# A change to a kernel

A Trainium2 kernel in raw Bass. Each change is traced through the code before it is run; then its result is given, and at the end why.

## The inputs

From the reference program:

~~~python
D_MODEL = 1024
BATCH = 1
SEQ = 256
DEPTH = 2
N_MIXERS = 2
N_A_LAYERS = (DEPTH + 1) // 2
N_B_LAYERS = DEPTH // 2
S5_WIDTH = D_MODEL // 2
S5_GROUP = 16
S5_GROUPS = S5_WIDTH // S5_GROUP
S5_STATE = 64
DT_MIN = 0.001
DT_MAX = 0.1
SB_HEAD_DIM = 64
SB_HEADS = D_MODEL // SB_HEAD_DIM
Q_BLOCK = 128
D_FF = 7 * D_MODEL // 2
N_EXPERTS = 8
TOP_K = 2
NORM_EPS = 1e-6
kernel_name = "hybrid_s5_stickbreaking_moe_sandwich_adaln"
_drawn_inputs = setup_inputs
def setup_inputs(seed: int = 0) -> dict:
    key = jax.random.key(seed)
    ks = jax.random.split(key, 24)
    f32 = jnp.float32
    def nrm(k, shape, std):
        return std * jax.random.normal(k, shape, f32)
    d, w, g, p, hh = D_MODEL, S5_WIDTH, S5_GROUPS, S5_STATE, S5_GROUP
    return {
        "x": nrm(ks[0], (BATCH, SEQ, d), 1.0),
        "c": nrm(ks[1], (BATCH, d), 1.0),
        "ada_w": nrm(ks[2], (DEPTH, d, 6 * d), d ** -0.5),
        "ada_b": nrm(ks[3], (DEPTH, 6 * d), 0.02),
        "norm_g": 1.0 + nrm(ks[4], (DEPTH, 4, d), 0.02),
        "s5_w_in": nrm(ks[5], (N_A_LAYERS, d, w), d ** -0.5),
        "s5_lambda_re": -0.5 + nrm(ks[6], (N_A_LAYERS, g, p), 0.01),
        "s5_lambda_im": math.pi * jnp.arange(p, dtype=f32) + nrm(ks[7], (N_A_LAYERS, g, p), 0.01),
        "s5_b_re": nrm(ks[8], (N_A_LAYERS, g, p, hh), (2.0 * hh) ** -0.5),
        "s5_b_im": nrm(ks[9], (N_A_LAYERS, g, p, hh), (2.0 * hh) ** -0.5),
        "s5_c_re": nrm(ks[10], (N_A_LAYERS, g, hh, p), 0.5 ** 0.5),
        "s5_c_im": nrm(ks[11], (N_A_LAYERS, g, hh, p), 0.5 ** 0.5),
        "s5_d": nrm(ks[12], (N_A_LAYERS, g, hh), 1.0),
        "s5_log_step": jax.random.uniform(ks[13], (N_A_LAYERS, g), f32,
                                          math.log(DT_MIN), math.log(DT_MAX)),
        "s5_w_out": nrm(ks[14], (N_A_LAYERS, w, 2 * d), w ** -0.5),
        "sb_w_qkv": nrm(ks[15], (N_B_LAYERS, d, 3 * d), d ** -0.5),
        "sb_w_out": nrm(ks[16], (N_B_LAYERS, d, d), d ** -0.5),
        "ffn_w_gate_up": nrm(ks[17], (N_A_LAYERS, d, 2 * D_FF), d ** -0.5),
        "ffn_w_down": nrm(ks[18], (N_A_LAYERS, D_FF, d), D_FF ** -0.5),
        "moe_w_router": nrm(ks[19], (N_B_LAYERS, d, N_EXPERTS), d ** -0.5),
        "moe_b_router": nrm(ks[20], (N_B_LAYERS, N_EXPERTS), 0.01),
        "moe_w_gate_up": nrm(ks[21], (N_B_LAYERS, N_EXPERTS, d, 2 * D_FF), d ** -0.5),
        "moe_w_down": nrm(ks[22], (N_B_LAYERS, N_EXPERTS, D_FF, d), D_FF ** -0.5),
    }
def setup_inputs(seed=0):
    import zlib
    import numpy as np
    out = dict(_drawn_inputs(seed))
    spreads = {}
    factors = {}
    for name, (base, spread) in spreads.items():
        noise = np.random.default_rng([zlib.crc32(name.encode()), seed]).standard_normal(out[name].shape)
        drawn = base * np.exp(spread * noise) if base else spread * noise
        out[name] = __import__('jax').numpy.asarray(drawn.astype(out[name].dtype))
    for name, factor in factors.items():
        out[name] = (out[name] * factor).astype(out[name].dtype)
    return out
~~~

## The kernel

This version passes the check below. Parts that the changes do not touch are left out, as marked.

~~~python
import math
from contextlib import ExitStack
import concourse.bass as bass
from concourse import mybir
F32 = mybir.dt.float32
F32R = mybir.dt.float32r
I32 = mybir.dt.int32
U32 = mybir.dt.uint32
ALU = mybir.AluOpType
ACT = mybir.ActivationFunctionType
AX = mybir.AxisListType
P = 128
D = 1024
KD = D // P
SEQ = 256
TT = SEQ // P
# ... lines 17 to 21 left out
NT = NBLK * TPB
HEADS = 16
DH = 64
FF = 7 * D // 2
FB = FF // 512
NE = 8
# ... lines 28 to 31 left out
RING = 7
# ... lines 33 to 37 left out
G_BANK, U_BANK, T_BANK, S_BANK, Y_BANK = 0, 1, 2, 3, 4
TAIL = 32
# ... lines 40 to 42 left out
PAIRS = NE // 2
W2 = 64
# ... lines 45 to 73 left out
CHUNK = 4
# ... lines 75 to 80 left out
def program(nc, x, c, ada_w, ada_b, norm_g, s5_w_in, s5_lambda_re, s5_lambda_im, s5_b_re, s5_b_im,
# ... lines 82 to 84 left out
    with ctx:
        def sb(name, shape, dt=F32):
            return ctx.enter_context(nc.sbuf_tensor(name, shape, dt))
        def sem(name):
            return ctx.enter_context(nc.semaphore(name))
        ps = ctx.enter_context(nc.psum_tensor("ps", [P, 8, 512], F32))
        x_sb = sb("x_sb", [P, TT, D])
        hn = sb("hn", [P, TT, D])
# ... lines 93 to 103 left out
        scale_c = sb("scale_c", [P, 4, KD])
# ... lines 105 to 108 left out
        cnt_i = sb("cnt_i", [1, 5, NE], I32)
        turn_i = sb("turn_i", [1, NE + 2], I32)
# ... lines 111 to 114 left out
        with ExitStack() as second:
            def sb2(name, shape):
                return second.enter_context(nc.sbuf_tensor(name, shape, F32))
# ... lines 118 to 179 left out
        aT = pl(2, 4, P)
        xe, xt = pl(KD, P), pl(KD, TAIL)
        a_sb, at_sb = pl(512), pl(P)
        atT = pl(2, 4, TAIL)
        sg, sgt = pl(512), pl(P)
        ysb = pl(2, D)
        scT = pl(2, SEQ)
        g1 = pl(TT, SEQ)
# ... lines 188 to 193 left out
        slots = pl(3, SEQ)
        xe2 = a_sb.rearrange("p (k n) -> p k n", n=W2)
        sg2 = c32[:, :, :].rearrange("p a b -> p (a b)")
        aT2 = tri[:, :].rearrange("p (j n) -> p j n", n=W2)
        gw_flat, ysb_flat = gw.rearrange("p a b -> p (a b)"), ysb.rearrange("p a b -> p (a b)")
        scT2 = gw_flat[:, 0:SEQ]
        g2 = gw_flat[:, SEQ:SEQ + TT * W2].rearrange("p (t n) -> p t n", n=W2)
        gw2 = ysb_flat[:, 0:TT * 3 * P].rearrange("p (t n) -> p t n", n=3 * P)
        ysb4 = ysb_flat.rearrange("p (a n) -> p a n", n=512)
        landed = [sem(f"landed{i}") for i in range(RING)]
        used = [sem(f"used{i}") for i in range(RING)]
# ... lines 205 to 238 left out
        weighted_done, xe_dve = sem("weighted_done"), sem("xe_dve")
        pick_done, onehot_done, xe_ps, xe_act, st_ps, st_done = (
            sem("pick_done"), sem("onehot_done"), sem("xe_ps"), sem("xe_act"), sem("st_ps"), sem("st_done"))
        ysb_act, ysb_dve, sc_ps, sc_done = sem("ysb_act"), sem("ysb_dve"), sem("sc_ps"), sem("sc_done")
        m_silu, m_act, m_tr, m_aT = sem("m_silu"), sem("m_act"), sem("m_tr"), sem("m_aT")
        t_gate, t_up, t_down, t_silu, t_act, t_tr, t_aT = (
            sem("t_gate"), sem("t_up"), sem("t_down"), sem("t_silu"), sem("t_act"), sem("t_tr"), sem("t_aT"))
# ... lines 246 to 268 left out
        def shift_col(s, k):
            layer, r = MODS_OF[s]
            return modc[:, layer, r + k // 4, k % 4:k % 4 + 1]
# ... lines 272 to 280 left out
        def gran4(n):
            return gran(n).rearrange("p (k n) -> p k n", k=4)
        def wait_landed(eng, n, turn=None):
            eng.wait_ge(landed[n % RING], 16 * (n // RING if turn is None else turn) + 16)
        def wait_used(eng, n, turn=None):
            eng.wait_ge(used[n % RING], (n // RING if turn is None else turn) + 1)
# ... lines 287 to 293 left out
        def above(eng, s, value):
            if not isinstance(value, int) or value > 0:
                eng.wait_ge(s, value)
        def expert_counts(eng, e):
            tails = eng.value_load(cnt_i[0:1, 1, bass.ds(e, 1)], min_val=0, max_val=FB * NE)
            kind = eng.value_load(cnt_i[0:1, 2, bass.ds(e, 1)], min_val=0, max_val=4)
            split = eng.value_load(cnt_i[0:1, 3, bass.ds(e, 1)], min_val=0, max_val=NE)
            def by_kind(whole, narrow):
                with eng.If(kind > 0):
                    with eng.If(kind > 1):
# ... lines 304 to 308 left out
                        with eng.Else():
                            narrow(((1, P), (0, P)))
                    with eng.Else():
                        narrow(((0, 64),))
                with eng.Else():
                    narrow(((0, 32),))
            return tails, split, by_kind
        def half3(h):
# ... lines 317 to 341 stand in the diff
            wait_used(eng, pair_place(what, f), pair_turn(p, what, f))
        def turned2(bank, dst, width):
            shares = P // width
            return (dst.rearrange("p (r c) n -> p r c n", r=shares)[:, :, :, 0:width],
                    ps[:, bank, 0:4 * width].rearrange("p (c r n) -> p r c n", r=shares, n=width))
# ... lines 347 to 430 left out
        def _(pool):
            count = [0]
            def link(ins):
                count[0] += 1
                ins.then_inc(pool_step, 1)
                pool.wait_ge(pool_step, count[0])
# ... lines 437 to 458 left out
            def mod_bias(layer, lo, hi, subs):
# ... lines 460 to 467 left out
                for s in subs:
                    link(pool.tensor_scalar(scale_c[:, s, :], mods(s, 1), 1.0, None, ALU.add))
                    pool.tensor_tensor(scale_c[:, s, :], scale_c[:, s, :], g_cols(s, 0), ALU.mult).then_inc(mod_done, 1)
# ... lines 471 to 493 left out
        def _(act):
# ... lines 495 to 593 left out
            for i in range(2):
                c_t = ps[:, 2 + i, :].rearrange("p (t g h) -> p t g h", g=2, h=HG)
                for g in range(2):
                    r = slice(NS * g, NS * g + NS)
                    act.activation(cT[r, i], c_t[r, :, g, :], ACT.Copy, scale=-1.0 if i else 1.0).then_inc(ct_done, 1)
# ... lines 599 to 607 left out
            act.activation(sinT, sinT, ACT.Sin, scale=SIN_SCALE).then_inc(table_done, 1)
            act.activation(cosT, cosT, ACT.Sin, scale=SIN_SCALE).then_inc(table_done, 1)
            act.wait_ge(blank_done, 2)
            act.wait_ge(ct_done, 4)
            for i in range(2):
                for g in range(2):
                    r = slice(NS * g, NS * g + NS)
                    act.activation(resp[r, i, :, 0, HG * g:HG * g + HG], cT[r, i], ACT.Copy).then_inc(resp_done, 1)
# ... lines 616 to 619 left out
            act.activation(lags[:, :, CHUNK - 1:, :].rearrange("p b k h -> p b (k h)"),
                           ps[:, 3, :].rearrange("p (b n) -> p b n", b=NBLK), ACT.Copy).then_inc(lags_done, 1)
# ... lines 622 to 653 left out
            def a_round(q, ch):
                act.wait_ge(tr_done, q + 1)
                act.activation(aT_hi[:, ch, :, :].rearrange("p k n -> p (k n)").bitcast(F32R),
                               ps[:, T_BANK if ch else U_BANK, :], ACT.Copy).then_inc(ahi_done, 1)
# ... lines 658 to 699 left out
            for r in range(4):
                wait_used(act, N_QKV + r)
                src = ps[:, 2 * (r % 2):2 * (r % 2) + 2, :].rearrange("p a (b n) -> p (a b) n", b=2)
                act.activation((qT if r < 2 else kT)[:, 4 * (r % 2):4 * (r % 2) + 4, :], src, ACT.Copy,
                               scale=DH ** -0.5 if r < 2 else 1.0).then_inc(qk_done, 1)
            def o_out(h):
                act.wait_ge(o_ps, h + 1)
                act.activation(oT[:, h, :], ps[:, 6 + h % 2, 0:256], ACT.Copy).then_inc(o_done, 1)
            for h in range(HEADS // 2 + 1):
                b = h % 2
                if h < HEADS // 2:
# ... lines 711 to 713 left out
                    act.activation(z_w[:, h % 3], ps[:, 2 * b:2 * b + 2, 0:384], ACT.Copy).then_inc(zcopy_done, 1)
# ... lines 715 to 717 left out
                    act.activation(z_e[:, b], z_e[:, b], ACT.Ln, bias=1.0).then_inc(ln_done, 1)
# ... lines 719 to 735 left out
            def gathered_out(e, skipped=False):
                act.wait_ge(xe_ps, 3 * e + 1)
                for k in range(KD // 2):
                    ins = act.activation(xe[:, k, :], ps[:, G_BANK, P * k:P * k + P], ACT.Identity,
                                         bias=shift_col(3, k), scale=scale_c[:, 3, k:k + 1])
                    if skipped and k == 0:
                        ins.then_inc(xe1_done, 1)
                ins.then_inc(xe_act, 1)
                act.wait_ge(xe_ps, 3 * e + 3)
                for k in range(KD):
                    ins = act.activation(xt[:, k, :], ps[:, S_BANK, TAIL * k:TAIL * k + TAIL], ACT.Identity,
                                         bias=shift_col(3, k), scale=scale_c[:, 3, k:k + 1])
                ins.then_inc(xe_act, 1)
            gathered_out(0)
# ... lines 750 to 760 stand in the diff
                    act.wait_ge(n_tr, p * FB + b)
                act.activation(sg2[:, 0:4 * width], ps[:, T_BANK, 0:4 * width], ACT.Silu).then_inc(n_silu, 1)
            def turned_second(p, b, width):
                act.wait_ge(n_tr, p * FB + b + 1)
                dst, src = turned2(T_BANK, aT2, width)
                act.activation(dst, src, ACT.Copy).then_inc(n_aT, 1)
            def pair_wide(p, tails, split, tail, width):
# ... lines 768 to 778 left out
                def silu_main(f):
# ... lines 780 to 782 left out
                    act.activation(sg[:, :], ps[:, G_BANK, :], ACT.Silu).then_inc(m_silu, 1)
                def silu_tail(f):
                    if tail and f < FB:
# ... lines 786 to 788 left out
                        act.activation(sgt[:, :], ps[:, S_BANK, TAIL_GATE:TAIL_GATE + P], ACT.Silu).then_inc(t_silu, 1)
                def turned_tail(f):
                    if tail:
                        act.wait_ge(t_tr, tails + f + 1)
                        act.activation(atT[:, f % 2], ps[:, S_BANK, TAIL_T:TAIL_T + P].rearrange("p (r n) -> p r n", n=TAIL),
                                       ACT.Copy).then_inc(t_aT, 1)
                for half in range(2):
                    act.wait_ge(xe_act, 2 * p + 2)
                    act.wait_ge(xe_dve, p + 1)
                    act.activation(x3_hi[:, 4 * half:4 * half + 4, :].bitcast(F32R), xe[:, 4 * half:4 * half + 4, :],
                                   ACT.Copy).then_inc(xhi_done, 1)
# ... lines 800 to 824 left out
            def pair_light(p):
                def silu_first(f):
# ... lines 827 to 829 left out
                    act.activation(sg[:, 0:4 * W2], ps[:, G_BANK, 0:4 * W2], ACT.Silu).then_inc(m_silu, 1)
                act.wait_ge(xe_act, 2 * p + 2)
                silu_first(0)
                for f in range(FB):
# ... lines 834 to 836 left out
                    dst, src = turned2(G_BANK, aT[:, 0], W2)
                    act.activation(dst, src, ACT.Copy).then_inc(m_aT, 1)
                    if f < FB - 1:
                        silu_first(f + 1)
                    if f:
                        turned_second(p, f - 1, W2)
                pair_end(p, W2, True)
# ... lines 844 to 851 stand in the diff
                    by_kind(lambda tail, width: pair_wide(p, tails, split, tail, width), lambda: pair_light(p))
            with act.Else():
                with nc.Fori(0, NE, engines=[act.engine], hint_back_edge=True) as e:
                    tails, split, by_kind = expert_counts(act, e)
                    moe_turn = lambda g: e * (PER_EXPERT // RING) + (N_MOE + g) // RING
                    def results_out(passes):
# ... lines 858 to 860 left out
                        ins.then_inc(ysb_act, 1)
                    def narrow(passes):
# ... lines 863 to 868 left out
                        def silu_item(f, ch, width):
                            if ch:
# ... lines 871 to 873 left out
                                act.activation(sg[:, 0:4 * width], ps[:, G_BANK, 0:4 * width], ACT.Silu).then_inc(t_silu, 1)
                            else:
# ... lines 876 to 880 left out
                                act.activation(sg[:, 0:4 * width], ps[:, G_BANK, 0:4 * width], ACT.Silu).then_inc(m_silu, 1)
                        def turned_item(f, ch, width):
# ... lines 883 to 889 left out
                            act.activation(dst, src, ACT.Copy).then_inc(t_aT if ch else m_aT, 1)
# ... lines 891 to 898 left out
                    def whole(tail):
# ... lines 900 to 913 left out
                        def silu_main(f):
# ... lines 915 to 917 left out
                            act.activation(sg[:, :], ps[:, G_BANK, :], ACT.Silu).then_inc(m_silu, 1)
# ... lines 919 to 925 left out
                        def turned_main(f):
                            act.wait_ge(m_tr, e * FB + f + 1)
                            act.activation(a3_hi[:, :, :].rearrange("p k n -> p (k n)").bitcast(F32R), ps[:, T_BANK, :],
                                           ACT.Copy).then_inc(a3_done, 1)
                        def turned_tail(f):
                            if tail:
                                act.wait_ge(t_tr, tails + f + 1)
                                act.activation(atT[:, f % 2], ps[:, S_BANK, TAIL_T:TAIL_T + P].rearrange("p (r n) -> p r n", n=TAIL),
                                               ACT.Copy).then_inc(t_aT, 1)
                        for half in range(2):
                            act.wait_ge(xe_act, 2 * e + 2)
                            act.wait_ge(xe_dve, e + 1)
                            act.activation(x3_hi[:, 4 * half:4 * half + 4, :].bitcast(F32R), xe[:, 4 * half:4 * half + 4, :],
                                           ACT.Copy).then_inc(xhi_done, 1)
# ... lines 940 to 962 left out
        def _(dve):
            count = [0]
            def link(ins):
                count[0] += 1
                ins.then_inc(dve_step, 1)
                dve.wait_ge(dve_step, count[0])
            def step(ins):
                count[0] += 1
                ins.then_inc(dve_step, 1)
            def stt(o, a, s, b, op0, op1):
                return dve.scalar_tensor_tensor(out=o, in0=a, scalar=s, in1=b, op0=op0, op1=op1)
# ... lines 974 to 1047 left out
            wide = lambda buffer: buffer[:, :].rearrange("p (t d h) -> p t d h", t=NT, d=CHUNK)
# ... lines 1049 to 1242 left out
            def minus_abs(h):
# ... lines 1244 to 1247 left out
                stt(z_e[:, h % 2], z, -1.0, z, ALU.mult, ALU.min).then_inc(zabs_done, 1)
            minus_abs(0)
            for h in range(HEADS // 2 + 1):
                if h < HEADS // 2:
# ... lines 1252 to 1256 left out
                    stt(z_p[:, b], z, 0.0, z_e[:, b], ALU.max, ALU.add).then_inc(sp_done, 1)
# ... lines 1258 to 1262 left out
                if h:
                    dve.wait_ge(wexp_done, h)
                    for g in range(2):
                        w = on_diagonal(z_w[:, (h - 1) % 3])[:, g]
                        stt(w, w, 1.0, mask[:, g], ALU.min, ALU.mult).then_inc(w_done, 1)
                if h < HEADS // 2:
                    dve.wait_ge(sfx_ps, h + 1)
                    z = z_w[:, h % 3]
                    stt(z, ps[:, 4:6, 0:384], -1.0, z, ALU.mult, ALU.add).then_inc(arg_done, 1)
# ... lines 1272 to 1277 left out
            dve.memset(scT, 0.0).then_inc(st_done, 1)
            dve.memset(ysb[:, 0, :], 0.0).then_inc(ysb_act, 1)
            dve.memset(ysb[:, 1, :], 0.0).then_inc(ysb_dve, 1)
# ... lines 1281 to 1317 left out
            one, two, before, kinds, splits, couples = (cnt[0:1, i, :] for i in range(6))
            total = rt[0:1, 0, 64:72]
            link(dve.tensor_copy(total, ps[0:1, S_BANK, 32:40]))
            def one_hot(e, expert):
                dve.tensor_copy(pick, rcol[:, bass.ds(expert, 1), :]).then_inc(pick_done, 1)
                dve.wait_ge(pick_done, e + 1)
                for tt in range(TT):
                    dve.tensor_scalar(g1[:, tt], steps[:, :], pick[:, 0, tt:tt + 1], None, ALU.is_equal
                                      ).then_inc(onehot_done, 1)
            one_hot(0, 0)
            spare = c32[0:1, :, :].rearrange("p a b -> p (a b)")
            wide, ahead_w, ahead_l, at_l, at_w, place = (spare[:, 8 * i:8 * i + 8] for i in range(6))
            left, bound, most, fits = (spare[:, i:i + 1] for i in range(48, 52))
            late, pair_l, pair_w = (spare[:, i:i + 8] for i in (208, 216, 224))
# ... lines 1332 to 1370 left out
            link(dve.tensor_scalar(two, total, P + 0.5, None, ALU.is_gt))
            link(dve.tensor_scalar(kinds, total, P + 32.5, None, ALU.is_gt))
            link(dve.tensor_scalar(splits, total, 64.5, None, ALU.is_gt))
            link(dve.tensor_tensor(splits, splits, kinds, ALU.subtract))
            for limit in (64.5, 32.5):
                link(stt(kinds, total, limit, kinds, ALU.is_gt, ALU.add))
# ... lines 1377 to 1385 stand in the diff
            link(dve.tensor_copy(two, splits))
            link(dve.tensor_tensor_scan(splits, one, two, 0.0, ALU.mult, ALU.add))
            link(dve.tensor_tensor(splits, splits, two, ALU.subtract))
            dve.tensor_copy(cnt_i[:, :, :], cnt[0:1, 1:6, :]).then_inc(route_done, 1)
            dve.wait_ge(route_done, 1)
            def gathered_out(e):
                dve.wait_ge(xe_ps, 3 * e + 2)
                for k in range(KD // 2, KD):
                    ins = dve.tensor_scalar(xe[:, k, :], ps[:, U_BANK, P * (k - 4):P * (k - 4) + P],
                                            scale_c[:, 3, k:k + 1], shift_col(3, k), ALU.mult, ALU.add)
                ins.then_inc(xe_dve, 1)
            def add_scattered(e, i):
                tt, h = divmod(i, 2)
                m = macc[:, tt, 512 * h:512 * h + 512]
                dve.wait_ge(sc_ps, 4 * e + i + 1)
# ... lines 1401 to 1408 stand in the diff
                    dve.tensor_scalar(g2[:, tt], steps[:, 0:W2], pick2[:, 0, tt:tt + 1], None, ALU.is_equal
                                      ).then_inc(onehot2_done, 1)
            def next_selection(p):
                first = dve.value_load(turn_i[0:1, bass.ds(p + 1, 1)], min_val=0, max_val=NE - 1)
                one_hot(p + 1, first)
            def second_out(p):
                dve.wait_ge(xe2_ps, p + 1)
                dve.tensor_tensor(xe2, ps[:, T_BANK, :].rearrange("p (k n) -> p k n", n=W2),
                                  scale_c[:, 3, :].unsqueeze(2).to_broadcast([P, KD, W2]), ALU.mult
                                  ).then_inc(xe2_scaled, 1)
# ... lines 1419 to 1431 stand in the diff
                dve.wait_ge(st_ps, 2 * p + 1)
                dve.tensor_copy(scT.rearrange("p a b -> p (a b)"), ps[:, U_BANK, :]).then_inc(st_done, 1)
                dve.wait_ge(st_ps, 2 * p + 2)
                dve.tensor_copy(scT2, ps[:, T_BANK, 0:SEQ]).then_inc(st_done, 1)
            def product_second(p, b, width):
                dve.wait_ge(n_silu, p * FB + b + 1)
                wait_used2(dve, p, "bu", b)
                dve.tensor_tensor(sg2[:, 0:4 * width], sg2[:, 0:4 * width], ps[:, T_BANK, 4 * W2:4 * W2 + 4 * width],
# ... lines 1440 to 1452 stand in the diff
                    what, f = main_granule(n)
                    place = pair_place(what, f)
                    dve.wait_ge(whi_done, (split + 1) * (2 * PER_EXPERT) + h + 1)
                    if tail:
                        dve.wait_ge({"ag": t_gate, "au": t_up, "ad": t_down}[what], tails + f + 1)
                    dve.tensor_tensor(ff_half(ring_lo[place % RING][:, :], half).bitcast(F32R),
                                      ff_half(gran(place), half), half3(h), ALU.subtract).then_inc(wlo_done, 1)
                def product_main(f):
                    dve.wait_ge(m_silu, p * FB + f + 1)
                    wait_used2(dve, p, "au", f)
                    dve.tensor_tensor(sg, sg, ps[:, U_BANK, :], ALU.mult).then_inc(m_act, 1)
                def product_tail(f):
                    if tail:
# ... lines 1466 to 1472 stand in the diff
                    dve.tensor_tensor(x3_lo[:, k, :].bitcast(F32R), xe[:, k, :], x3_hi[:, k, :], ALU.subtract
                                      ).then_inc(xlo_done, 1)
# ... lines 1475 to 1482 stand in the diff
                        product_tail(f)
                    w_rest(2 * n + 2)
                    if f == 0:
                        for i in range(4):
                            add_scattered(p + PAIRS, i)
# ... lines 1488 to 1502 left out
            def pair_light(p):
                def product_first(f):
                    dve.wait_ge(m_silu, p * FB + f + 1)
# ... lines 1506 to 1514 stand in the diff
                for f in range(FB):
                    product_first(f)
                    if f:
                        product_second(p, f - 1, W2)
# ... lines 1519 to 1524 stand in the diff
            with dve.Else():
                with nc.Fori(0, NE, engines=[dve.engine], hint_back_edge=True) as e:
                    tails, split, by_kind = expert_counts(dve, e)
                    moe_turn = lambda g: e * (PER_EXPERT // RING) + (N_MOE + g) // RING
                    def next_one_hot(e):
                        expert = dve.value_load(turn_i[0:1, bass.ds(e + 1, 1)], min_val=0, max_val=NE)
# ... lines 1531 to 1535 left out
                    def keep_weights():
                        dve.wait_ge(st_ps, e + 1)
                        dve.wait_ge(sc_ps, 4 * e + 4)
                        dve.tensor_copy(scT.rearrange("p a b -> p (a b)"), ps[:, T_BANK, :]).then_inc(st_done, 1)
                    def results_out(passes):
# ... lines 1541 to 1543 left out
                        ins.then_inc(ysb_dve, 1)
# ... lines 1545 to 1570 left out
                    def whole(tail):
# ... lines 1572 to 1584 left out
                        def product_main(f):
# ... lines 1586 to 1589 left out
                            dve.tensor_tensor(a_sb, sg, ps[:, U_BANK, :], ALU.mult).then_inc(m_act, 1)
# ... lines 1591 to 1644 left out
        def _(pe):
# ... lines 1646 to 1660 left out
            def ada(i, lo=0, hi=4):
# ... lines 1662 to 1666 left out
                for k in range(lo, hi):
                    for j in range(4):
# ... lines 1669 to 1672 left out
                        if k == 3 and part_k:
                            ins.then_inc(used[places[r] % RING], 1)
# ... lines 1675 to 1855 left out
            def ff_down(f):
# ... lines 1857 to 1868 left out
                ins.then_inc(used[(ff_place(g)) % RING], 1)
            for f in range(FB):
# ... lines 1871 to 1875 left out
                ff_in(g, G_BANK, 1).then_inc(gate1_done, 1)
# ... lines 1877 to 1881 left out
                ff_in(g, S_BANK, 0).then_inc(used[(ff_place(g)) % RING], 1)
# ... lines 1883 to 1885 left out
                ff_in(g + 1, U_BANK, 1).then_inc(up1_done, 1)
                ff_in(g + 1, T_BANK, 0).then_inc(used[(ff_place(g + 1)) % RING], 1)
# ... lines 1888 to 1900 left out
            for r in range(4):
# ... lines 1902 to 1912 left out
                ins.then_inc(used[n % RING], 1)
            for r in range(2):
# ... lines 1915 to 1920 left out
                ins.then_inc(used[n % RING], 1)
# ... lines 1922 to 1962 left out
            for r in range(2):
# ... lines 1964 to 1971 left out
                ins.then_inc(used[n % RING], 1)
# ... lines 1973 to 1986 left out
            def gather(e, skipped=False):
                pe.wait_ge(onehot_done, 2 * e + 2)
                for k in range(KD):
                    for tt in range(TT):
                        ins = pe.matmul(ps[:, G_BANK + k // 4, P * (k % 4):P * (k % 4) + P], hn[:, tt, P * k:P * k + P],
                                        g1[:, tt, 0:P], start=tt == 0, stop=tt == TT - 1)
                        if skipped and k == 0 and tt == 0:
                            ins.then_inc(xe1_ps, 1)
                    if k % 4 == 3:
                        ins.then_inc(xe_ps, 1)
                for k in range(KD):
                    for tt in range(TT):
                        ins = pe.matmul(ps[:, S_BANK, TAIL * k:TAIL * k + TAIL], hn[:, tt, P * k:P * k + P],
                                        g1[:, tt, P:P + TAIL], start=tt == 0, stop=tt == TT - 1)
                ins.then_inc(xe_ps, 1)
            def scatter(e, channels=2):
                pe.wait_ge(ysb_act, e + 1)
                pe.wait_ge(ysb_dve, e + 1)
                pe.wait_ge(st_done, e + 1)
                for i in range(4):
# ... lines 2007 to 2010 left out
                    ins.then_inc(sc_ps, 1)
# ... lines 2012 to 2014 left out
            rank = lambda i: ps[:, S_BANK, 16 + 8 * i:24 + 8 * i]
            pe.matmul(rank(0), strict[:, :], chosen[0], start=True, stop=True)
            pe.matmul(rank(1), ones[:, :], chosen[0], start=True, stop=False)
            pe.matmul(rank(1), strict[:, :], chosen[1], start=False, stop=True)
            pe.matmul(rank(2), ones[:, :], chosen[0], start=True, stop=False)
# ... lines 2020 to 2025 stand in the diff
                    for tt in range(TT):
                        ins = pe.matmul(ps[:, T_BANK, W2 * k:W2 * k + W2], hn[:, tt, P * k:P * k + P], g2[:, tt, :],
                                        start=tt == 0, stop=tt == TT - 1)
                ins.then_inc(xe2_ps, 1)
            def pair_weights(p):
# ... lines 2031 to 2037 left out
                for tt in range(TT):
                    ins = pe.transpose(ps[:, T_BANK, P * tt:P * tt + P], gw2[:, tt, 2 * P:3 * P], ident[:, :])
                ins.then_inc(st_ps, 1)
            def scatter_pair(p):
                pe.wait_ge(ysb_act, p + 2)
# ... lines 2043 to 2054 stand in the diff
                    for r in range(shares):
                        ins = pe.matmul(dst[width * r:width * r + width, 0:cols], x[:, k, 0:width],
# ... lines 2057 to 2068 stand in the diff
                return ins
            def turn_light(bank, a, width):
                for c in range(4 * width // P):
                    ins = pe.transpose(ps[:, bank, P * c:P * c + P], a[:, P * c:P * c + P], ident[:, :])
                return ins
            def second_in(p, what, b, width):
# ... lines 2075 to 2082 left out
                at = 4 * W2 if what == "bu" else 0
                shared(ps[:, T_BANK, at:at + 4 * W2], xe2, gran8(n), width).then_inc(used[n % RING], 1)
            def second_turn(p, b, width):
                pe.wait_ge(n_act, p * FB + b + 1)
                turn_light(T_BANK, sg2, width).then_inc(n_tr, 1)
            def second_down(p, b, width):
# ... lines 2089 to 2102 stand in the diff
                    if not tail or f == FB:
                        return
                    n = pair_place(what, f)
# ... lines 2106 to 2110 left out
                    shared(ps[:, S_BANK, at:at + P], xt, gran8(n), TAIL).then_inc(done, 1)
                def tail_turn(f):
                    if tail:
                        pe.wait_ge(t_act, tails + f + 1)
                        pe.transpose(ps[:, S_BANK, TAIL_T:TAIL_T + P], sgt, ident[:, :]).then_inc(t_tr, 1)
                def tail_down(f):
                    if not tail:
                        return
                    n = pair_place("ad", f)
                    wait_landed2(pe, p, "ad", f)
# ... lines 2121 to 2127 stand in the diff
                    return [w.rearrange("p (k n) -> p k n", n=cols) for w in (half3(2 * n + half), low)]
                def done_half(ins, n, half):
                    ins.then_inc(used[pair_place(*main_granule(n)) % RING] if half else h0_read, 1)
                def main_in(n, bank):
# ... lines 2132 to 2155 left out
                def main_down(f):
                    pe.wait_ge(m_aT, p * FB + f + 1)
                    if f == 0:
                        pe.wait_ge(sc_done, 4 * (p + PAIRS) + 8)
                    for half in range(2):
                        hi, low = halves(3 * f + 2, half, D)
                        for i in range(2):
                            j = 2 * half + i
                            for h in range(2):
                                c = slice(512 * h, 512 * h + 512)
                                ins = split_product(ps[:, Y_BANK + h, :], (a3_hi[:, j, :], a3_lo[:, j, :]),
                                                    (hi[:, i, c], low[:, i, c]), f == 0 and j == 0,
                                                    f == FB - 1 and j == 3)
                        done_half(ins, 3 * f + 2, half)
# ... lines 2170 to 2176 stand in the diff
                    tail_turn(f)
                    if f:
                        second_in(p, "bg", f - 1, width)
# ... lines 2180 to 2193 left out
            def pair_light(p):
                def first_in(what, f):
                    n = pair_place(what, f)
                    wait_landed2(pe, p, what, f)
                    bank = G_BANK if what == "ag" else U_BANK
# ... lines 2199 to 2202 left out
                    shared(ps[:, bank, :], xe, gran8(n), W2).then_inc(used[n % RING], 1)
                def first_turn(f):
                    pe.wait_ge(m_act, p * FB + f + 1)
                    turn_light(G_BANK, sg, W2).then_inc(m_tr, 1)
                def first_down(f):
                    n = pair_place("ad", f)
                    wait_landed2(pe, p, "ad", f)
# ... lines 2210 to 2220 stand in the diff
                    if f:
                        second_in(p, "bg", f - 1, W2)
                    first_turn(f)
                    if f:
                        second_in(p, "bu", f - 1, W2)
# ... lines 2226 to 2228 left out
                    if f > 1:
                        second_down(p, f - 2, W2)
                    if f:
                        second_turn(p, f - 1, W2)
# ... lines 2233 to 2238 stand in the diff
                    scatter_pair(p)
            with pe.Else():
                with nc.Fori(0, NE, engines=[pe.engine], hint_back_edge=True) as e:
# ... lines 2242 to 2250 left out
                    def narrow(passes):
                        scatter_weights()
                        pe.wait_ge(xe_act, 2 * e + 2)
                        pe.wait_ge(xe_dve, e + 1)
# ... lines 2255 to 2279 left out
                        def gate_product(f, ch, width):
# ... lines 2281 to 2283 left out
                            product(G_BANK, ch, gran8(n), width).then_inc(t_gate if ch else used[n % RING], 1)
                        def up_product(f, ch, width):
# ... lines 2286 to 2288 left out
                            product(U_BANK, ch, gran8(n), width).then_inc(t_up if ch else used[n % RING], 1)
# ... lines 2290 to 2308 left out
                        def down_product(f, ch, width):
# ... lines 2310 to 2325 left out
                            ins.then_inc(t_down if ch else used[n % RING], 1)
# ... lines 2327 to 2338 left out
                    def whole(tail):
# ... lines 2340 to 2354 left out
                        def tail_down(g, f):
# ... lines 2356 to 2365 left out
                            ins.then_inc(t_down, 1)
# ... lines 2367 to 2371 left out
                        def main_in(g, f, bank, free):
# ... lines 2373 to 2375 left out
                            for half in range(2):
# ... lines 2377 to 2392 left out
                                ins.then_inc(used[n % RING] if half else h0_read, 1)
# ... lines 2394 to 2467 left out
~~~

## The check

Each version is built for the chip and then run in the instruction-level simulator with its race detector on. The run must end, and the outputs must be finite and agree with the reference within bounds. A version can fail by a data race, a semaphore race, a deadlock, NaN or inf, wrong values, a read of memory that it has not written, or a refusal by the build. The simulator fills memory that was never written with NaN and refuses most reads of bytes that still belong to an earlier tile.

## Change 1, to the kernel above

~~~diff
--- before.py
+++ after.py
@@ -317,25 +317,30 @@
             return w3[:, h % 3, :]
         def expert_pairs(eng, p):
             tails = eng.value_load(cnt_i[0:1, 1, bass.ds(p, 1)], min_val=0, max_val=FB * NE)
-            kind = eng.value_load(cnt_i[0:1, 4, bass.ds(p, 1)], min_val=0, max_val=3)
+            kind = eng.value_load(cnt_i[0:1, 4, bass.ds(p, 1)], min_val=0, max_val=4)
             split = eng.value_load(cnt_i[0:1, 3, bass.ds(p, 1)], min_val=0, max_val=NE)
             def by_kind(wide, light):
-                with eng.If(kind > 1):
-                    with eng.If(kind > 2):
-                        light()
+                with eng.If(kind < 1):
+                    wide(True, TAIL)
+                with eng.Else():
+                    with eng.If(kind < 2):
+                        wide(False, TAIL)
                     with eng.Else():
-                        wide(False, W2)
-                with eng.Else():
-                    with eng.If(kind > 0):
-                        wide(True, W2)
-                    with eng.Else():
-                        wide(True, TAIL)
+                        with eng.If(kind < 3):
+                            light()
+                        with eng.Else():
+                            with eng.If(kind < 4):
+                                wide(True, W2)
+                            with eng.Else():
+                                wide(False, W2)
             return tails, split, by_kind
         def paired(eng):
             return eng.value_load(turn_i[0:1, NE + 1:NE + 2], min_val=0, max_val=1)
         def main_granule(n):
             f, i = divmod(n, 3)
             return ("ag", "au", "ad")[i], f
+        def gathered(k):
+            return ps[:, (G_BANK, U_BANK, S_BANK)[k // 3], (P + TAIL) * (k % 3):(P + TAIL) * (k % 3) + P + TAIL]
         def wait_landed2(eng, p, what, f):
             wait_landed(eng, pair_place(what, f), pair_turn(p, what, f))
         def wait_used2(eng, p, what, f):
@@ -750,11 +755,21 @@
             act.wait_ge(route_done, 1)
             def pair_out(p, light):
                 wait_used2(act, p, "ad", FB - 1)
-                if light:
-                    act.activation(ysb4[:, 2, :], ps[:, Y_BANK + 2, :], ACT.Copy).then_inc(ysb_act, 1)
-                else:
+                if not light:
                     act.activation(ysb4[:, 0, :], ps[:, Y_BANK, :], ACT.Copy)
-                    act.activation(ysb4[:, 2, :], ps[:, Y_BANK + 2, :], ACT.Copy).then_inc(ysb_act, 1)
+                act.activation(ysb4[0:64, 2, :], ps[0:64, Y_BANK + 2, :], ACT.Copy)
+                act.activation(ysb4[64:P, 3, :], ps[64:P, Y_BANK + 2, :], ACT.Copy)
+            def second_results(p):
+                wait_used2(act, p, "bd", FB - 1)
+                act.activation(ysb4[64:P, 2, :], ps[64:P, Y_BANK + 3, :], ACT.Copy).then_inc(ysb_act, 1)
+            def next_out(e):
+                act.wait_ge(xe_ps, 3 * e + 3)
+                for k in range(KD // 2):
+                    act.activation(xe[:, k, :], gathered(k)[:, 0:P], ACT.Identity, bias=shift_col(3, k),
+                                   scale=scale_c[:, 3, k:k + 1])
+                    ins = act.activation(xt[:, k, :], gathered(k)[:, P:P + TAIL], ACT.Identity, bias=shift_col(3, k),
+                                         scale=scale_c[:, 3, k:k + 1])
+                ins.then_inc(xe_act, 2)
             def silu_second(p, b, width):
                 wait_used2(act, p, "bg", b)
                 if b:
@@ -844,8 +859,9 @@
             def pair_end(p, width, light):
                 pair_out(p, light)
                 silu_second(p, FB - 1, width)
-                gathered_out(p + 1)
+                next_out(p + 1)
                 turned_second(p, FB - 1, width)
+                second_results(p)
             with act.If(paired(act) > 0):
                 with nc.Fori(0, PAIRS, engines=[act.engine], hint_back_edge=True) as p:
                     tails, split, by_kind = expert_pairs(act, p)
@@ -1377,9 +1393,11 @@
             link(dve.tensor_tensor(kinds, kinds, two, ALU.add))
             half_n = slice(0, PAIRS)
             step(dve.memset(couples, 0.0))
-            step(dve.tensor_scalar(late[:, half_n], kinds[:, half_n], 1.0, -1.0, ALU.max, ALU.mult))
-            link(stt(late[:, PAIRS:], kinds[:, PAIRS:], 0.5, two[:, half_n], ALU.is_lt, ALU.mult))
-            step(stt(couples[:, half_n], late[:, half_n], 4.0, late[:, PAIRS:], ALU.add, ALU.subtract))
+            link(dve.tensor_scalar(late[:, half_n], kinds[:, half_n], 1.5, None, ALU.is_gt))
+            step(stt(late[:, PAIRS:], kinds[:, PAIRS:], 0.5, late[:, half_n], ALU.is_gt, ALU.mult))
+            link(dve.tensor_tensor(late[:, half_n], late[:, half_n], two[:, half_n], ALU.add))
+            link(stt(couples[:, half_n], late[:, PAIRS:], 3.0, late[:, half_n], ALU.mult, ALU.subtract))
+            link(dve.tensor_scalar(couples[:, half_n], couples[:, half_n], 2.0, None, ALU.add))
             link(dve.tensor_tensor_scan(before, one, two, 0.0, ALU.mult, ALU.add))
             link(dve.tensor_tensor(before, before, two, ALU.subtract))
             link(dve.tensor_scalar(before, before, float(FB), None, ALU.mult))
@@ -1401,8 +1419,8 @@
                 dve.wait_ge(sc_done, 4 * e + i + 1)
                 dve.tensor_tensor(m, m, ps[:, Y_BANK + i, :], ALU.add).then_inc(sc_done, 1)
             gathered_out(0)
-            def pair_selection(p):
-                second = dve.value_load(turn_i[0:1, bass.ds(p + PAIRS, 1)], min_val=0, max_val=NE - 1)
+            def second_selection(p):
+                second = dve.value_load(turn_i[0:1, bass.ds(p + PAIRS, 1)], min_val=0, max_val=NE)
                 dve.tensor_copy(pick2, rcol[:, bass.ds(second, 1), :]).then_inc(pick2_done, 1)
                 dve.wait_ge(pick2_done, p + 1)
                 for tt in range(TT):
@@ -1419,13 +1437,21 @@
                 dve.wait_ge(xe2_scaled, p + 1)
                 dve.tensor_tensor(xe2, xe2, mods(3, 0).unsqueeze(2).to_broadcast([P, KD, W2]), ALU.add
                                   ).then_inc(xe2_done, 1)
+            def next_out(e):
+                dve.wait_ge(xe_ps, 3 * e + 3)
+                for k in range(KD // 2, KD):
+                    dve.tensor_scalar(xe[:, k, :], gathered(k)[:, 0:P], scale_c[:, 3, k:k + 1], shift_col(3, k),
+                                      ALU.mult, ALU.add)
+                    ins = dve.tensor_scalar(xt[:, k, :], gathered(k)[:, P:P + TAIL], scale_c[:, 3, k:k + 1],
+                                            shift_col(3, k), ALU.mult, ALU.add)
+                ins.then_inc(xe_dve, 1)
             def weigh_pair(p, first, width):
                 dve.wait_ge(sc_ps, 4 * (p + PAIRS) + 4)
                 for tt in range(TT):
                     for at, numbers in first:
                         dve.tensor_scalar(gw2[:, tt, at:at + numbers.shape[-1]], numbers, pick[:, 0, tt:tt + 1],
                                           pick[:, 0, 2 + tt:3 + tt], ALU.is_equal, ALU.mult)
-                    dve.tensor_scalar(gw2[:, tt, 2 * P:3 * P], slots[:, 0 if width == TAIL else 1, 0:P],
+                    dve.tensor_scalar(gw2[:, tt, P + 64:2 * P + 64], slots[:, 0 if width == TAIL else 1, 0:P],
                                       pick2[:, 0, tt:tt + 1], pick2[:, 0, 2 + tt:3 + tt], ALU.is_equal, ALU.mult
                                       ).then_inc(weighted_done, 1)
             def keep_pair_weights(p):
@@ -1440,13 +1466,15 @@
                                   ALU.mult).then_inc(n_act, 1)
             def pair_end(p, width, light):
                 next_selection(p)
+                second_selection(p + 1)
                 if not light:
                     wait_used2(dve, p, "ad", FB - 1)
                     dve.tensor_copy(ysb4[:, 1, :], ps[:, Y_BANK + 1, :])
-                gathered_out(p + 1)
+                next_out(p + 1)
                 product_second(p, FB - 1, width)
                 wait_used2(dve, p, "bd", FB - 1)
-                dve.tensor_copy(ysb4[:, 3, :], ps[:, Y_BANK + 3, :]).then_inc(ysb_dve, 1)
+                dve.tensor_copy(ysb4[0:64, 3, :], ps[0:64, Y_BANK + 3, :]).then_inc(ysb_dve, 1)
+                second_out(p + 1)
             def pair_wide(p, tails, split, tail, width):
                 def w_rest(h):
                     n, half = divmod(h, 2)
@@ -1466,7 +1494,6 @@
                         dve.wait_ge(t_silu, tails + f + 1)
                         dve.wait_ge(t_up, tails + f + 1)
                         dve.tensor_tensor(sgt, sgt, ps[:, S_BANK, TAIL_UP:TAIL_UP + P], ALU.mult).then_inc(t_act, 1)
-                pair_selection(p)
                 for half in range(2):
                     k = slice(4 * half, 4 * half + 4)
                     dve.wait_ge(xhi_done, split * 2 + 2 + half + 1)
@@ -1475,8 +1502,7 @@
                 w_rest(0)
                 product_tail(0)
                 w_rest(1)
-                second_out(p)
-                weigh_pair(p, ((0, slots[:, 2, :]),), width)
+                weigh_pair(p, ((0, slots[:, 2, 0:P + 64]), (2 * P + 64, slots[:, 2, P:P + 64])), width)
                 for f in range(FB):
                     n = 3 * f
                     if f:
@@ -1506,9 +1532,7 @@
                     wait_used2(dve, p, "au", f)
                     dve.tensor_tensor(sg[:, 0:4 * W2], sg[:, 0:4 * W2], ps[:, U_BANK, 0:4 * W2], ALU.mult
                                       ).then_inc(m_act, 1)
-                pair_selection(p)
-                second_out(p)
-                weigh_pair(p, ((0, slots[:, 1, P:2 * P]), (P, slots[:, 1, 0:P])), W2)
+                weigh_pair(p, ((0, slots[:, 1, P:2 * P]), (P, slots[:, 1, 0:64]), (2 * P + 64, slots[:, 1, 0:64])), W2)
                 for i in range(4):
                     add_scattered(p + PAIRS, i)
                 keep_pair_weights(p)
@@ -1519,6 +1543,8 @@
                 pair_end(p, W2, True)
             with dve.If(paired(dve) > 0):
                 dve.memset(rt[:, 0, 72:73], 0.0).then_inc(sc_done, 4 * PAIRS)
+                second_selection(0)
+                second_out(0)
                 with nc.Fori(0, PAIRS, engines=[dve.engine], hint_back_edge=True) as p:
                     tails, split, by_kind = expert_pairs(dve, p)
                     by_kind(lambda tail, width: pair_wide(p, tails, split, tail, width), lambda: pair_light(p))
@@ -2020,6 +2046,13 @@
             pe.matmul(rank(2), ones[:, :], chosen[1], start=False, stop=True).then_inc(rank_ps, 1)
             gather(0)
             pe.wait_ge(route_done, 1)
+            def next_gather(e):
+                pe.wait_ge(onehot_done, 2 * e + 2)
+                for k in range(KD):
+                    for tt in range(TT):
+                        ins = pe.matmul(gathered(k), hn[:, tt, P * k:P * k + P], g1[:, tt, 0:P + TAIL],
+                                        start=tt == 0, stop=tt == TT - 1)
+                ins.then_inc(xe_ps, 3)
             def gather_second(p):
                 pe.wait_ge(onehot2_done, 2 * p + 2)
                 for k in range(KD):
@@ -2043,12 +2076,10 @@
                 pe.wait_ge(ysb_dve, p + 2)
                 for i in range(4):
                     tt, h = divmod(i, 2)
-                    rows_h = slice(64 * h, 64 * h + 64)
                     tokens_t = slice(P * tt, P * tt + P)
                     pe.matmul(ps[:, Y_BANK + i, :], scT[:, 0, tokens_t], ysb4[:, h, :], start=True, stop=False)
-                    pe.matmul(ps[:, Y_BANK + i, :], scT[rows_h, 1, tokens_t], ysb4[rows_h, 2, :], start=False, stop=False)
-                    pe.matmul(ps[:, Y_BANK + i, :], scT2[rows_h, tokens_t], ysb4[rows_h, 3, :], start=False, stop=True
-                              ).then_inc(sc_ps, 1)
+                    pe.matmul(ps[:, Y_BANK + i, :], (scT2 if h else scT[:, 1, :])[:, tokens_t], ysb4[:, 2 + h, :],
+                              start=False, stop=True).then_inc(sc_ps, 1)
             def shared(dst, x, weights, width):
                 shares, cols = P // width, 4 * width
                 for k in range(KD):
@@ -2057,12 +2088,12 @@
                                         weights[:, k, cols * r:cols * r + cols], start=k == 0, stop=k == KD - 1,
                                         tile_position=(0, width * r))
                 return ins
-            def shared_down(bank, a, weights, width, first, last):
+            def shared_down(bank, a, weights, width, first, last, upper):
                 shares = P // width
                 step_j = shares // 2
                 for i in range(4 // step_j):
                     for r in range(shares):
-                        h, j = r // step_j, step_j * i + r % step_j
+                        h, j = r // step_j ^ upper, step_j * i + r % step_j
                         ins = pe.matmul(ps[width * r:width * r + width, bank, :], a[:, j, 0:width],
                                         weights[:, j, 512 * h:512 * h + 512], start=first and i == 0,
                                         stop=last and i == 4 // step_j - 1, tile_position=(0, width * r))
@@ -2089,14 +2120,15 @@
                 n = pair_place("bd", b)
                 wait_landed2(pe, p, "bd", b)
                 pe.wait_ge(n_aT, p * FB + b + 1)
-                shared_down(Y_BANK + 3, aT2, gran4(n), width, b == 0, b == FB - 1).then_inc(used[n % RING], 1)
+                shared_down(Y_BANK + 3, aT2, gran4(n), width, b == 0, b == FB - 1, 1).then_inc(used[n % RING], 1)
             def pair_end(p, width):
                 second_in(p, "bg", FB - 1, width)
-                gather(p + 1)
+                next_gather(p + 1)
                 second_in(p, "bu", FB - 1, width)
                 second_down(p, FB - 2, width)
                 second_turn(p, FB - 1, width)
                 second_down(p, FB - 1, width)
+                gather_second(p + 1)
             def pair_wide(p, tails, split, tail, width):
                 place = lambda r: dict(tile_position=(0, TAIL * r))
                 def tail_in(what, f, at, done):
@@ -2121,7 +2153,7 @@
                     pe.wait_ge(t_aT, tails + f + 1)
                     if f == 0:
                         pe.wait_ge(sc_done, 4 * (p + PAIRS) + 8)
-                    shared_down(Y_BANK + 2, atT[:, f % 2], gran4(n), TAIL, f == 0, f == FB - 1).then_inc(t_down, 1)
+                    shared_down(Y_BANK + 2, atT[:, f % 2], gran4(n), TAIL, f == 0, f == FB - 1, 0).then_inc(t_down, 1)
                 def halves(n, half, cols):
                     pe.wait_ge(wlo_done, (split + 1) * (2 * PER_EXPERT) + 2 * n + half + 1)
                     low = ff_half(ring_lo[pair_place(*main_granule(n)) % RING][:, :], half)
@@ -2170,7 +2202,6 @@
                 pe.wait_ge(xe_act, 2 * p + 2)
                 pe.wait_ge(xe_dve, p + 1)
                 tail_in("ag", 0, TAIL_GATE, t_gate)
-                gather_second(p)
                 for f in range(FB):
                     tail_in("au", f, TAIL_UP, t_up)
                     main_gate(f)
@@ -2210,11 +2241,10 @@
                     pe.wait_ge(m_aT, p * FB + f + 1)
                     if f == 0:
                         pe.wait_ge(sc_done, 4 * (p + PAIRS) + 8)
-                    shared_down(Y_BANK + 2, aT[:, 0], gran4(n), W2, f == 0, f == FB - 1).then_inc(used[n % RING], 1)
+                    shared_down(Y_BANK + 2, aT[:, 0], gran4(n), W2, f == 0, f == FB - 1, 0).then_inc(used[n % RING], 1)
                 pe.wait_ge(xe_act, 2 * p + 2)
                 pe.wait_ge(xe_dve, p + 1)
                 first_in("ag", 0)
-                gather_second(p)
                 pair_weights(p)
                 for f in range(FB):
                     first_in("au", f)
@@ -2233,6 +2263,7 @@
                 pair_end(p, W2)
             with pe.If(paired(pe) > 0):
                 pe.transpose(ps[:, T_BANK, 0:P], ident[:, :], ident[:, :]).then_inc(sc_ps, 4 * PAIRS)
+                gather_second(0)
                 with nc.Fori(0, PAIRS, engines=[pe.engine], hint_back_edge=True) as p:
                     tails, split, by_kind = expert_pairs(pe, p)
                     by_kind(lambda tail, width: pair_wide(p, tails, split, tail, width), lambda: pair_light(p))
~~~

### Trace

1. Hunks in order.
 - `expert_pairs`: kind range 0..4, new If tree. New `gathered(k)`: banks G, U, S (0, 1, 3), 160 columns each.
 - ACT: `pair_out` split by partition halves, new `second_results` (Y_BANK+3 rows 64:128), new `next_out` (`xe`, `xt` for k 0..3, `xe_act` +2), new `pair_end` order.
 - DVE: new `couples` arithmetic. `pair_selection` becomes `second_selection`, with bound NE. New `next_out` (k 4..7, `xe_dve`).
 - DVE, continued: `weigh_pair` columns moved. `pair_end` does the next pair's selection and `second_out`. Pair 0's selection moves before the loop.
 - PE: `next_gather` (`xe_ps` +3), fuller `scatter_pair`, `shared_down(..., upper)`, and `gather_second` moved to `pair_end` and before the loop.

2. Kind code. With `two` as total > 128.5, the printed sums give `kinds` 0 for ≤32, 1 for 33–64, 2 for 65–128, 3 for 129–160. New code: A = kinds_a > 1.5, B = (kinds_b > 0.5)·A, couples = 3B − (A + two) + 2.
 - a ≤ 1 gives 2, which is `light()`.
 - a = 2 gives 1 (b = 0: wide(False, TAIL)) or 4 (b = 1: wide(False, W2)).
 - a = 3 gives 0 (wide(True, TAIL)) or 3 (wide(True, W2)).
 The tree agrees on all five. The old code gave 3 / 2 / 0 / 1 for light / (False, W2) / (True, TAIL) / (True, W2), so only a = 2, b = 0 gets a narrower `width`, and b ≤ 32 there. Reads after writes follow a `link`. The `step` result `late[PAIRS:]` is covered by the next `link`, whose count includes it. That `link` overwrites `late[:, half_n]`, which the `step` reads: a write after a read on one engine, with no wait between.

3. `gathered(k)`: k = 0..2 in bank 0, 3..5 in bank 1, 6..7 in bank 3. The last column is 160·2 + 160 = 480, under 512. Each k finishes its start/stop group before the next start clears the bank's bits, so data survives, as the Trainium skill's PSUM page states (bits cleared, not data).

4. Counts for the gather. `gather(0)` gives `xe_ps` 3; `next_gather(1)` gives 6, and `next_out(1)` waits 6. After p = 3, e = 4 gives 15 and the wait is 15. `xe_act` is 2 after `gathered_out(0)`, then +2 each, against `2 * p + 2`. `xe_dve` is 1, then +1, against `p + 1`. `xt` for k 4..7 now comes from DVE. `tail_in("ag", 0, ...)` follows both `xe_act` and `xe_dve` waits, so it is covered. Old readers of `xe` and `xt` on PE precede `next_gather` in PE order, and both writers wait for `xe_ps`.

5. Is the bank content free when `next_gather` writes? It uses the same banks and place as the old `gather(p + 1)`. `tail_down` waits `t_aT`, `main_down` and `first_down` wait `m_aT`, so readers have finished.

6. Do ACT and DVE collide? ACT reads k = 3 from bank 1 in all 128 partitions, after three pairs of bank 0 reads. DVE reads k = 4, 5 from bank 1 first. Both start at `xe_ps` 3e+3 and nothing orders them. The PSUM page says reads against reads of one bank × quadrant also raise a collision. In time, DVE's four bank-1 instructions come first, while ACT's six bank-0 instructions come first on its side, so overlap is unlikely but not excluded by a semaphore. There is no data conflict, since both only read. Bank 7 (`Y_BANK + 3`): ACT reads rows 64:128 and DVE rows 0:64, different quadrants, which the same page allows. The bank 1 question remains as a risk.

7. Second expert's selection. `second_selection(0)` brings `pick2_done` to 1 and `onehot2_done` to 2; pre-loop `gather_second(0)` waits 2 and gives `xe2_ps` 1; `second_out(0)` waits 1. In p = 0, `second_selection(1)` brings them to 2 and 4; `gather_second(1)` waits 4, `second_out(1)` waits `xe2_ps` 2. In p = 3 the values are 5, 10, 5. `pick2` is overwritten only in `pair_end`, after `weigh_pair(p)` in DVE order. `g2` is overwritten after `second_out(p)` saw `xe2_ps`, so PE has read it.

8. Is index p + 1 + PAIRS = 8 legal? `turn_i` has NE + 2 = 10 columns. The bound is now NE, and the unpaired `next_one_hot` also loads column 8 at e = 7 with that bound. The fill of `turn_i` and `rcol` is left out. The extra gather's result is used by no pair.

9. `xe2` (`a_sb`) and T_BANK. `gather_second(p + 1)` follows `second_down(p, FB - 1)`, which waits `n_aT`, hence after `turned_second` read T; `second_turn` waited `n_act`, hence after `product_second`. `second_out(p + 1)` writes `xe2` after `xe2_ps`, so after PE's last `second_in`. Later T writes by `pair_weights` need `gw2` from `weigh_pair`, which DVE issues after `second_out`, with `xe2_scaled` waited in between. The wait lines of `pair_weights` are left out.

10. Output layout. For `upper` = 0, rows 0:64 hold h = 0 and rows 64:128 h = 1. Python parses `r // step_j ^ upper` as `(r // step_j) ^ upper`, so `upper` = 1 swaps them. Then `ysb4[:, 2]` is first extra (0:64) and second (64:128), both h = 0; `ysb4[:, 3]` is second (0:64) and first extra (64:128), both h = 1. Weight columns: 0:128 main, 128:192 first extra, 192:256 second, 256:320 second, 320:384 first extra. The transposes put 128:256 in `scT[:, 1]` and 256:384 in `scT2`. These match `(scT2 if h else scT[:, 1, :])` row for row. The old rows 64:128 of a numbers column carried the same slots for h = 1 as rows 0:64 for h = 0, so using `slots[:, 2, P:P + 64]` twice needs that repeat; `shared_down` places both halves by the same slot.

11. Writers of `ysb4` before scatter: ACT ends with `second_results` (`ysb_act`), DVE with the rows 0:64 copy (`ysb_dve`). One increment each per pair, against `p + 2` with the initial memsets. Y+2 and Y+3 reads are before those increments, so scatter's writes follow. `gw2` covers ysb columns 0:768 and does not meet `ysb4` rows 2 or 3.

12. Deadlock? PE: bg, `next_gather`, bu, down, turn, down, `gather_second`. ACT: `pair_out`, `silu_second`, `next_out`, `turned_second`, `second_results`. DVE: selections, copy, `next_out`, `product_second`, bd wait, copy, `second_out`. Each wait is met by an earlier item on the other queue; `onehot2_done` comes before DVE blocks. No cycle.

13. Forecast. Values, counts and layout close. The riskiest new access is bank 1 read by both ACT (k = 3) and DVE (k = 4, 5) with no order. Both start after `act.wait_ge(xe_ps, 3 * e + 3)` and DVE's equal wait, both are reads, and ACT reaches it last while DVE reaches it first. A pass is the likelier result, with a bank conflict as the main alternative.

Verdict before the run: it passes the check (chance of passing: 73 in 100).

### Result

The version failed with a data race.

~~~text
PsumBankConflict: PSUM bank conflict (core 0): Activation READ(ps) and the earlier DVE READ(ps) both use PSUM bank 1, partitions 0-31, and nothing orders them: the earlier instruction is DVE instruction #498 and engine Activation is only synchronized with DVE instructions through #490.
Prior Instruction I-5498 : DVE TensorScalarPtr out=[dt.float32@arena_set+5280:[[13580, 128], [1, 32]]] in=[dt.float32@ps_set+960:[[4096, 128], [1, 32]], dt.float32@scale_c_set+29:[[32, 128], [1, 1]], dt.float32@modc_set+77:[[96, 128], [1, 1]]] op0=AluOpType.mult reverse0=False op1=AluOpType.add reverse1=False apply_transpose=False is_tensor_scalar_addr=False is_scalar_tensor_tensor=False is_tensor_tensor_scan=False negate_second_output=False 
Current Instruction I-2022 : ACT Activation out=[dt.float32@arena_set+4480:[[13580, 128], [1, 128]]] in=[dt.float32@ps_set+512:[[4096, 128], [1, 128]], dt.float32@modc_set+75:[[96, 128], [1, 1]], dt.float32@scale_c_set+27:[[32, 128], [1, 1]], 0] func=ActivationFunctionType.Identity 
~~~

## Trying a fix

Step 6 found this. Activation I-2022 is `next_out` at k = 3 (`ps` column 512, bank 1); DVE I-5498 is k = 5 (column 960, the same bank). Splitting at k = 3, where `gathered` changes bank, leaves bank 0 to ACT and banks 1 and 3 to DVE.

~~~diff
--- before.py
+++ after.py
@@ -765,5 +765,5 @@
             def next_out(e):
                 act.wait_ge(xe_ps, 3 * e + 3)
-                for k in range(KD // 2):
+                for k in range(3):
                     act.activation(xe[:, k, :], gathered(k)[:, 0:P], ACT.Identity, bias=shift_col(3, k),
                                    scale=scale_c[:, 3, k:k + 1])
@@ -1440,5 +1440,5 @@
             def next_out(e):
                 dve.wait_ge(xe_ps, 3 * e + 3)
-                for k in range(KD // 2, KD):
+                for k in range(3, KD):
                     dve.tensor_scalar(xe[:, k, :], gathered(k)[:, 0:P], scale_c[:, 3, k:k + 1], shift_col(3, k),
                                       ALU.mult, ALU.add)
~~~

ACT now reads only bank 0 and DVE only banks 1 and 3, so the two `next_out` blocks share no bank. All increments keep their counts. DVE takes over k = 3 of `xe` and `xt`; their readers wait for both `xe_act` and `xe_dve`, and `xhi_done` and `xe_ps` order the overwrite. The remaining risk is a fault further on that this one hid, such as the ninth selection or the left-out waits of `pair_weights`. Chance of passing: 83 in 100.

The patched version passed the check.

The passing run confirms the missing order as the fault, and the split cures it: inside `next_out` the engines share no bank. No order was added; the even four-and-four split is given up. The forecast's "their readers wait for both" is inexact: DVE's `x3_lo` lines wait for `xhi_done`, which ACT raises after both waits. The waits of `pair_weights` are not printed, so the forecast could not check them. The patched version was not run on a chip.

## Why change 1 failed

Two engines on one PSUM bank and quadrant need an order, even for two reads: the rule stands on the Trainium skill's PSUM page. Before the change, `gather` chose its bank by `k // 4`, which agreed with the split at `KD // 2`, and ACT alone read the tails in `S_BANK`.

If the two reads overlap on a chip, the page gives `PSUM_COLLISION` and mostly wrong data for the readers.

The trace in hindsight. Step 6 found the exact place and then discounted it: "overlap is unlikely but not excluded by a semaphore". It also said "There is no data conflict, since both only read", just after citing that read against read raises a collision. The check asks for an order, not for unlikely timing, so `k // 3` against `KD // 2` and the two equal waits already settled the forecast as a failure. Step 13 ranked likely timing above a missing order and called a pass the likelier result.

Step 6's instruction counts were right: ACT issues six reads of bank 0 before k = 3, and DVE four of bank 1. But counts give no bound on when DVE's four bank-1 reads end.

The patched version, which passed, keeps step 8's extra gather at index 8, so that question was no fault for this check.

To carry over. When a change repacks PSUM results into banks, recompute which k lands in which bank and compare that with how the readers are split between engines. Accesses by two engines to one bank and quadrant, reads included, need a semaphore order; otherwise they must go to separate banks or separate quadrants, however far apart they seem in time.
